# A change to a kernel

A Trainium2 kernel in raw Bass. Each change is traced through the code before it is run; then its result is given, and at the end why.

## The inputs

From the reference program:

~~~python
D_MODEL = 1024
BATCH = 1
SEQ = 1024
DEPTH = 1
HEAD_DIM = 64
N_ATTN_HEADS = 12
ATTN_WIDTH = N_ATTN_HEADS * HEAD_DIM
CONV_CHANNELS = D_MODEL // 4
MIX_WIDTH = ATTN_WIDTH + CONV_CHANNELS
IN_WIDTH = 3 * ATTN_WIDTH + 2 * CONV_CHANNELS
CONV_WIDTH = 31
DILATED_BRANCHES = ((128, 1), (512, 4), (2048, 16))
ATTN_BLOCK = 128
ROPE_THETA = 500000.0
ROPE_DIM = HEAD_DIM // 4
N_EXPERTS = 32
TOP_K = 4
D_FF = D_MODEL
SWIGLU_LIMIT = 7.0
SWIGLU_ALPHA = 1.702
MOE_BLOCK = 128
PLE_DIM = 256
NORM_EPS = 1e-6
kernel_name = "hymba_dilated_conformer_moe_ple_layer"
_drawn_inputs = setup_inputs
def setup_inputs(seed: int = 0) -> dict:
    key = jax.random.key(seed)
    ks = jax.random.split(key, 24)
    f32 = jnp.float32
    nrm = lambda k, shape, scale: jax.random.normal(k, shape, f32) * scale
    gain = lambda k, shape: 1.0 + 0.05 * jax.random.normal(k, shape, f32)
    x = jax.random.normal(ks[0], (BATCH, SEQ, D_MODEL), f32)
    p = jax.random.normal(ks[1], (DEPTH, BATCH, SEQ, PLE_DIM), f32)
    offsets = jax.random.randint(ks[2], (BATCH, 1), 0, 4096, dtype=jnp.int32)
    positions = offsets + jnp.arange(SEQ, dtype=jnp.int32)[None, :]
    return {
        "x": x,
        "p": p,
        "positions": positions,
        "g_mix_pre": gain(ks[3], (DEPTH, D_MODEL)),
        "w_in": nrm(ks[4], (DEPTH, D_MODEL, IN_WIDTH), D_MODEL ** -0.5),
        "w_dw": nrm(ks[5], (DEPTH, CONV_WIDTH, 1, CONV_CHANNELS), CONV_WIDTH ** -0.5),
        "b_dw": nrm(ks[6], (DEPTH, CONV_CHANNELS), 0.01),
        "g_conv_ln": gain(ks[7], (DEPTH, CONV_CHANNELS)),
        "b_conv_ln": nrm(ks[8], (DEPTH, CONV_CHANNELS), 0.01),
        "w_out": nrm(ks[9], (DEPTH, MIX_WIDTH, D_MODEL), MIX_WIDTH ** -0.5),
        "g_mix_post": gain(ks[10], (DEPTH, D_MODEL)),
        "g_ffn_pre": gain(ks[11], (DEPTH, D_MODEL)),
        "w_router": nrm(ks[12], (DEPTH, D_MODEL, N_EXPERTS), D_MODEL ** -0.5),
        "b_router": nrm(ks[13], (DEPTH, N_EXPERTS), 0.01),
        "w_gate_up": nrm(ks[14], (DEPTH, N_EXPERTS, D_MODEL, 2 * D_FF), D_MODEL ** -0.5),
        "b_gate_up": nrm(ks[15], (DEPTH, N_EXPERTS, 2 * D_FF), 0.01),
        "w_down": nrm(ks[16], (DEPTH, N_EXPERTS, D_FF, D_MODEL), D_FF ** -0.5),
        "b_down": nrm(ks[17], (DEPTH, N_EXPERTS, D_MODEL), 0.01),
        "g_ffn_post": gain(ks[18], (DEPTH, D_MODEL)),
        "w_ple": nrm(ks[19], (DEPTH, PLE_DIM, D_MODEL), PLE_DIM ** -0.5),
        "w_ple_gate": nrm(ks[20], (DEPTH, D_MODEL, D_MODEL), D_MODEL ** -0.5),
        "g_ple_post": gain(ks[21], (DEPTH, D_MODEL)),
    }
def setup_inputs(seed=0):
    import zlib
    import numpy as np
    out = dict(_drawn_inputs(seed))
    spreads = {}
    factors = {'b_gate_up': 8.0, 'b_down': 8.0}
    for name, (base, spread) in spreads.items():
        noise = np.random.default_rng([zlib.crc32(name.encode()), seed]).standard_normal(out[name].shape)
        drawn = base * np.exp(spread * noise) if base else spread * noise
        out[name] = __import__('jax').numpy.asarray(drawn.astype(out[name].dtype))
    for name, factor in factors.items():
        out[name] = (out[name] * factor).astype(out[name].dtype)
    return out
~~~

## The kernel

This version passes the check below. Parts that the changes do not touch are left out, as marked.

~~~python
from contextlib import ExitStack
import concourse.bass as bass
from concourse import mybir
P = 128
F32 = mybir.dt.float32
F32R = mybir.dt.float32r
I32 = mybir.dt.int32
U32 = mybir.dt.uint32
ALU = mybir.AluOpType
ACT = mybir.ActivationFunctionType
T = 1024
D = 1024
NT = T // P
KD = D // P
HEADS = 12
HD = 64
AW = HEADS * HD
PAIRS = HEADS // 2
CC = 256
TAPS = 31
TAPS_PER_PAIR = (TAPS - 1) // PAIRS
E = 32
TOPK = 4
DFF = 1024
PLE = 256
EPS = 1e-6
LIMIT = 7.0
ALPHA = 1.702
NEG = -1.0e30
BLK = 2 * P
MAX_ITEMS = E + T * TOPK // (BLK + 1)
MAX_BLOCKS = E + T * TOPK // P
PIECES = 12
RAW = 6
HI = 6
LO = 4
GROUP = 32
TWO_PI = 6.283185307179586
# ... lines 39 to 41 left out
ROUND = 1.5 * 2.0 ** 23
PI_IN = 3.1415925
class Count:
    def __init__(self, start=0):
        self.start, self.n = start, 0
    def up(self, k=1):
        self.n += k
        return self.start + self.n
def layer(nc, x, p_in, positions, g_mix_pre, w_in, w_dw, b_dw, g_conv_ln, b_conv_ln, w_out, g_mix_post,
# ... lines 51 to 53 left out
    with outer:
        stack = [outer]
        def sb(name, shape, dt=F32):
            return stack[-1].enter_context(nc.sbuf_tensor(name, shape, dt))
        def sem(name):
            return outer.enter_context(nc.semaphore(name))
        bank = outer.enter_context(nc.psum_tensor("bank", [P, 8, 512], F32))
        def banks(b, n=1):
            return bank[:, b:b + n, :].rearrange("p b c -> p (b c)")
        h1_dram = nc.dram_tensor("h1_scratch", (T, D), F32, kind="Internal").ap()
        u2_dram = nc.dram_tensor("u2_scratch", (T, D), F32, kind="Internal").ap()
        list_dram = nc.dram_tensor("token_list", (E * T, 1), I32, kind="Internal").ap()
        y_dram = nc.dram_tensor("expert_rows", (MAX_BLOCKS * P, D), F32, kind="Internal").ap()
        bias_dram = nc.dram_tensor("bias_parts", (E, 2, 3 * D), F32, kind="Internal").ap()
        tab_dram = nc.dram_tensor("item_table", (P, 8), I32, kind="Internal").ap()
        cst = sb("cst", [P, 416 + 8])
        ident = cst[:, 0:128]
# ... lines 71 to 78 left out
        small = sb("small", [P, P * 8])
        tab = small[0:1, :].bitcast(I32)
        raw = sb("raw", [P, RAW, 4, 512])
        zeros = sb("zeros", [P, 256])
# ... lines 83 to 86 left out
        mixT = xall
# ... lines 88 to 93 left out
        qraw = sb("qraw", [P, T])
        rotc = sb("rotc", [P, T])
        qsw = sb("qsw", [P, T])
        qT = [sb(f"qT{i}", [P, T]) for i in range(2)]
        kT = [sb(f"kT{i}", [P, T]) for i in range(2)]
        S = [sb(f"S{i}", [P, T]) for i in range(4)]
        PT = sb("PT", [P, 2, 2, 512])
        mlog = sb("mlog", [P, T])
        cosT = sb("cosT", [P, T])
        sinT = sb("sinT", [P, T])
        glu = sb("glu", [P, 2, TAPS - 1 + T])
        conv = sb("conv", [P, 2, T])
        o_sb = small[:, 0:2 * P].rearrange("p (i n) -> p i n", i=2)
        stat = small[:, 2 * P:2 * P + 64]
        gpre = small[:, 320:320 + KD]
        wdw = small[:, 336:336 + 2 * TAPS].rearrange("p (c k) -> p c k", c=2)
        cvec = small[:, 400:406].rearrange("p (k c) -> p k c", k=3)
        wconv = raw[:, 0:2].rearrange("p a b c -> p (a b c)").rearrange("p (k n) -> p k n", k=KD)
        V = raw[:, 0:3].rearrange("p a b c -> p (a b c)").rearrange("p (t n) -> p t n", t=NT)
        wv = xall[:, 0:PAIRS].rearrange("p a b -> p (a b)").rearrange("p (k n) -> p k n", k=KD)
        bias_all = raw[:, 3:6].rearrange("p a b c -> p (a b c)")[0:E, 0:3 * D]
        bias_top = raw[:, 3:6].rearrange("p a b c -> p (a b c)")[0:E, 3 * D:6 * D]
        stack.pop()
        mid.close()
        proj = ExitStack()
# ... lines 119 to 138 left out
        M = sb("M", [P, E])
# ... lines 140 to 206 left out
        zeros_set = sem("zeros_set")
        rows_zero = sem("rows_zero")
# ... lines 209 to 237 left out
        qk_ready = sem("qk_ready")
        v_done = sem("v_done")
        v_ready = sem("v_ready")
        s_done = sem("s_done")
        mask_done = sem("mask_done")
        negmax = sem("negmax")
        exp_done = sem("exp_done")
        pt_done = sem("pt_done")
        pt_act = sem("pt_act")
        pt_dve = sem("pt_dve")
        pv_done = sem("pv_done")
        rden_done = sem("rden_done")
        o_ready = sem("o_ready")
        ot_done = sem("ot_done")
        mix_ready = sem("mix_ready")
        ln_dve = sem("ln_dve")
        ln_pe = sem("ln_pe")
        ln_act = sem("ln_act")
        stage2_end = sem("stage2_end")
        wout_in = sem("wout_in")
        vec3_in = sem("vec3_in")
        xr_in = [sem(f"xr_in{i}") for i in range(2)]
        stage_a = sem("stage_a")
        out_done = sem("out_done")
        a3 = sem("a3")
        d3 = sem("d3")
# ... lines 264 to 323 left out
        EXPERT, ROW, TWO, NTWO, LIVE, BEFORE, START, YROW = range(8)
        ITEM_MAX = {EXPERT: E - 1, ROW: E * T - BLK, TWO: 1, NTWO: MAX_ITEMS, LIVE: 1, BEFORE: MAX_ITEMS,
                    YROW: (MAX_BLOCKS - 2) * P}
        def read(eng, n, what):
            return eng.value_load(tab[0:1, bass.ds(n * 8 + what, 1)], min_val=0, max_val=ITEM_MAX[what])
        def hold(eng, s, value):
            eng.wait_ge(s, value)
            eng.sem_inc(tick, 1)
# ... lines 332 to 334 left out
        TWO_STEP = 37
        TABLE_STEP = 43
        STEPS = PAIRS * NT
        def part(i):
            return 1 if i < 4 else 2
        def width(i, c):
            n = (i + 1) * P
            return min(n, 512) if c == 0 else n - 512
        def chunk(s, c):
            g, i = s // NT, s % NT
            return 12 * g + (i if i < 4 else 2 * i - 4) + c
        def late(s):
            return 4 * (s // NT) + max(s % NT - 4, 0)
        def proj_part(s):
            g, i = s // NT, s % NT
            if i < 6:
                pair, j = g + 1, 1 + i // 2
            else:
                pair, j = g + 2, 0
            return (pair, j) if pair < PAIRS else None
        def group(pair, j):
            return 4 * pair + j
        MEAN = {4 * NT + 6: 0, 4 * NT + 7: 1}
        VAR = {5 * NT + 1: 0, 5 * NT + 2: 1}
        SQUARES, ROOT, AFFINE, GATES, CONV_OUT = 5 * NT, 5 * NT + 3, 5 * NT + 4, 5 * NT + 5, 5 * NT + 6
        def col(v, n):
            return v.rearrange("(k p) -> p k", p=P)
        def expert_piece(sp, e, c, slot):
            dst = raw[:, slot]
            if c < 8:
                j, half = c // 2, c % 2
                rows = w_gate_up[0, bass.ds(e, 1), half * 512:half * 512 + 512, :].rearrange(
                    "e (k p) n -> p (e k) n", p=P)
                sp.dma_start(dst[:, :, 0:256], rows[:, :, j * 256:j * 256 + 256]).then_inc(raw_in[slot], 16)
                sp.dma_start(dst[:, :, 256:512],
                             rows[:, :, DFF + j * 256:DFF + j * 256 + 256]).then_inc(raw_in[slot], 16)
# ... lines 371 to 375 left out
        def raw_value(n, c):
            first = 32
            second = 32 if c % RAW < 2 else 16
            return n * (first + second) + (first if c < RAW else first + second)
        class Items:
            def __init__(self, eng, name, fields):
                self.eng, self.fields = eng, fields
                self.reg = {f: eng.alloc_register(f"{name}_item{f}") for f in fields}
                self.twos = eng.alloc_register(f"{name}_twos")
                eng.reg_mov(self.twos, 0)
                self.ahead(0)
            def ahead(self, n):
                for f in self.fields:
                    self.eng.reg_mov(self.reg[f], read(self.eng, n, f))
            def value(self, f):
                return self.eng.snap(self.reg[f], min_val=0, max_val=ITEM_MAX[f])
# ... lines 392 to 404 left out
        def gate_bank(blocks, b, q):
            return banks(2 * b + q % 2) if len(blocks) == 2 else banks(2 + q % 2)
        def down_bank(b, d):
            return banks(2 * b + d)
        def pool_fin(pool):
            def fetch5(i, s):
                t = 2 * i + s
                hold(pool, rsel_set, t + 1)
                for k in range(TOPK):
                    pool.indirect_dma_start(out=yg[s][:, k], out_offset=None, in_=y_dram,
                                            in_offset=bass.IndirectOffsetOnAxis(ap=rsel[:, s, k:k + 1], axis=0)
                                            ).then_inc(yg_in[s], 16)
            with pool.Fori(0, NT // 2) as i:
                fetch5(i, 0)
                fetch5(i, 1)
        def experts_pe(pe):
            pe.wait_ge(bias_zero, 2)
            def turn_rows(b, k, before):
                pe.wait_ge(xg_in[b], 16 * k + 16)
                if b == 1:
                    pe.wait_ge(xlo_ready[0], before)
                elif before is not None:
                    pe.wait_ge(xlo_ready[1], before)
                for j in range(KD):
                    mm = pe.transpose(banks(4, 2)[:, j * P:j * P + P], xg[:, b, j * P:j * P + P], ident)
                mm.then_inc(xt4_done[b], 1)
            def turn_hidden(b, j, k):
                pe.wait_ge(hid_ready[b], 4 * k + j + 1)
                pe.wait_ge(hlo_ready[b], 4 * k + j)
                for h in range(2):
                    mm = pe.transpose(banks(6 + b)[:, h * P:h * P + P], hid[:, b, j % 2, h * P:h * P + P], ident)
                mm.then_inc(ht_done[b], 1)
            def gate_bank_free(blocks, n, b, q, k, k1):
                if q >= 2:
                    pe.wait_ge(gu_used[b], 4 * k + q - 1)
                elif len(blocks) == 2 and b == 0:
                    pe.wait_ge(y_used[0][q], n)
                else:
                    pe.wait_ge(y_used[1][q], k1)
                    pe.wait_ge(gu_used[0], 4 * n)
            def bias_row(dst, q, b, kind):
                mm = pe.matmul(dst, one_r[:], bsp[:, q * 512:q * 512 + 512], start=True, stop=False)
                if b == 0 and q in (3, 5):
                    mm.then_inc(bias_used[kind], 1)
            def three(dst, stat_hi, stat_lo, b, kt, c, w, last):
                hi, lo = whi[:, c % HI, w], wlo[:, c % LO, w]
                pe.matmul(dst, stat_hi[:, b, kt], hi, start=False, stop=False)
                pe.matmul(dst, stat_lo[:, b, kt], hi, start=False, stop=False)
                return pe.matmul(dst, stat_hi[:, b, kt], lo, start=False, stop=last)
            def gate_piece(blocks, n, b, c, k, k1):
                q, half = c // 2, c % 2
                dst = gate_bank(blocks, b, q)
                if half == 0:
                    gate_bank_free(blocks, n, b, q, k, k1)
                    if q == 0:
                        pe.wait_ge(xlo_ready[b], k + 1)
                        pe.wait_ge(bias_in[0], 16 * n + 16)
                    bias_row(dst, q, b, 0)
                for j in range(4):
                    mm = three(dst, xhi, xlo, b, half * 4 + j, c, j, half == 1 and j == 3)
                return mm
# ... lines 466 to 543 left out
            def ffn_part(i, s):
                t = 2 * i + s
                act.wait_ge(ffn_act, 2 * t)
                act.wait_ge(ffn_dve, F5 * t + 4)
                act.activation(junk5[:], ffn[:], ACT.Square, accum_out=st5[:, s, 0:1]).then_inc(ffn_act, 1)
                act.wait_ge(ffn_dve, F5 * t + 6)
                act.activation(st5[:, s, 2:3], st5[:, s, 1:2], ACT.Sqrt).then_inc(ffn_act, 1)
            def columns5(i, s):
                act.wait_ge(t5_done, 2 * i + s + 1)
                act.activation(h2T[:].rearrange("p k n -> p (k n)"), banks(0, 2), ACT.Copy).then_inc(t5_ready, 1)
                act.activation(pT[:].rearrange("p k n -> p (k n)"), banks(2)[:, 0:2 * P], ACT.Copy).then_inc(t5_ready, 1)
            def gates5(i, s):
                t = 2 * i + s
                act.wait_ge(g5_done, t + 1)
                act.wait_ge(ple_act, 3 * t)
                act.activation(sg5[:], banks(4, 2), ACT.Sigmoid).then_inc(ple_act, 1)
            def ple_part(i, s):
                t = 2 * i + s
                act.wait_ge(ple_read, t + 1)
                act.activation(sg5[:], ple[:], ACT.Square, accum_out=st5[:, s, 3:4]).then_inc(ple_act, 1)
                act.wait_ge(ple_dve, L5 * t + 2)
                act.activation(st5[:, s, 5:6], st5[:, s, 4:5], ACT.Sqrt).then_inc(ple_act, 1)
            def two_tiles(i, s, j, r):
                ffn_part(j, r)
                gates5(i, s)
                columns5(j, r)
                ple_part(i, s)
# ... lines 571 to 581 left out
            def split_lo(n, c):
                dve.wait_ge(hi_ready, PIECES * n + c + 1)
                dve.tensor_tensor(wlo[:, c % LO], raw[:, c % RAW], whi[:, c % HI].bitcast(F32),
                                  ALU.subtract).then_inc(lo_ready, 1)
            def columns(b, k):
                dve.wait_ge(xhi_ready[b], k + 1)
                dve.tensor_tensor(xlo[:, b].rearrange("p k n -> p (k n)"), banks(4, 2),
                                  xhi[:, b].rearrange("p k n -> p (k n)").bitcast(F32),
                                  ALU.subtract).then_inc(xlo_ready[b], 1)
            def clamp(blocks, b, j, k):
                if b == 1:
                    dve.wait_ge(gu_done, 4 * k + j + 1)
                src = gate_bank(blocks, b, j)
                dve.wait_ge(hid_ready[b], 4 * k + j)
                dve.tensor_scalar(gat[:, b], src[:, 0:256], LIMIT, None, ALU.min).then_inc(gat_ready[b], 1)
                dve.tensor_scalar(upc[:, b], src[:, 256:512], LIMIT, -LIMIT, ALU.min, ALU.max).then_inc(gu_used[b], 1)
            def gated(b, j, k):
                dve.wait_ge(sig_done[b], 4 * k + j + 1)
                dve.tensor_tensor(sig[:, b], gat[:, b], sig[:, b], ALU.mult).then_inc(gs_done[b], 1)
                dve.wait_ge(gs_done[b], 4 * k + j + 1)
                if j >= 2:
                    dve.wait_ge(ht_done[b], 4 * k + j - 1)
                else:
                    dve.wait_ge(ht_done[b], 4 * k)
                dve.scalar_tensor_tensor(out=hid[:, b, j % 2], in0=upc[:, b], scalar=1.0, in1=sig[:, b],
                                         op0=ALU.add, op1=ALU.mult).then_inc(hid_ready[b], 1)
            def hidden(b, j, k):
                dve.wait_ge(hhi_ready[b], 4 * k + j + 1)
                dve.tensor_tensor(hlo[:, b, 2 * j:2 * j + 2].rearrange("p k n -> p (k n)"), banks(6 + b)[:, 0:256],
                                  hhi[:, b, 2 * j:2 * j + 2].rearrange("p k n -> p (k n)").bitcast(F32),
                                  ALU.subtract).then_inc(hlo_ready[b], 1)
# ... lines 613 to 651 left out
            def pick(i, s):
                t = 2 * i + s
                dve.tensor_copy(rsel[:, s], row_of[:, bass.ds(t, 1)].rearrange("p t k -> p (t k)")).then_inc(rsel_set, 1)
# ... lines 655 to 703 left out
            def pair5(i, following=True):
                ffn_part(i, 1)
                ple_part(i, 0)
                ffn_part(i + 1, 0, following)
                ple_part(i, 1)
# ... lines 709 to 715 left out
        def _(sp):
# ... lines 717 to 720 left out
            def load_q(g):
                sp.dma_start(wq[:], w_in[0, :, g * P:g * P + P].rearrange("(k p) n -> p k n", p=P)).then_inc(wq_in, 16)
            def load_k(g):
                sp.dma_start(wk[:], w_in[0, :, AW + g * P:AW + g * P + P].rearrange(
                    "(k p) n -> p k n", p=P)).then_inc(wk_in, 16)
            def swap(g, m):
                half = HD // 8
                sp.wait_ge(raw_ready, group(g, 2 * m + 1) + 1)
                sp.wait_ge(qk_ready, 2 * g + m) if g or m else sp.wait_ge(swap_zero, 1)
                for r in (0, HD):
                    sp.dma_start(qsw[r:r + half], qraw[r + half:r + 2 * half]).then_inc(swap_in, 16)
                    sp.dma_start(qsw[r + half:r + 2 * half], qraw[r:r + half]).then_inc(swap_in, 16)
# ... lines 733 to 760 left out
            for c in range(3, RAW):
                expert_piece(sp, 0, c, c)
            sp.wait_ge(pv_done, STEPS)
            for c in range(3):
                expert_piece(sp, 0, c, c)
            sp.wait_ge(stage2_end, 4)
            sp.dma_start(wr[:], w_router[0].rearrange("(k p) n -> p k n", p=P)).then_inc(vec3_in, 16)
            sp.dma_start(br[:], b_router[0].partition_broadcast(P)).then_inc(vec3_in, 16)
# ... lines 769 to 774 left out
            def store3(i, s):
                t = 2 * i + s
                sp.wait_ge(d3, D3 * t + 4)
                sp.dma_start(h1_dram[bass.ds(t * P, P), :], h1[s][:]).then_inc(h1_out[s], 16)
                sp.wait_ge(d3, D3 * t + 7)
                sp.dma_start(u2_dram[bass.ds(t * P, P), :], u2[s][:]).then_inc(u2_out[s], 16)
# ... lines 781 to 795 left out
            def bias_rows(e, k):
                lo, hi = (0, 2 * DFF) if k == 0 else (2 * DFF, 3 * DFF)
                sp.dma_start(bsp[0:2, lo:hi].bitcast(F32),
                             bias_dram[bass.ds(e, 1), :, lo:hi].rearrange("e t n -> (e t) n")).then_inc(bias_in[k], 16)
# ... lines 800 to 832 left out
            def load5(i, s):
                t = 2 * i + s
                sp.dma_start(h2[s][:], h1_dram[bass.ds(t * P, P), :]).then_inc(h5_in[s], 16)
                sp.dma_start(pt[s][:], p_in[0, 0, bass.ds(t * P, P), :]).then_inc(h5_in[s], 16)
            def store5(i, s):
                t = 2 * i + s
                sp.wait_ge(ple_dve, L5 * t + L5)
                sp.dma_start(out[0, bass.ds(t * P, P), :], h2[s][:]).then_inc(out_dma[s], 16)
# ... lines 841 to 852 left out
        def _(pool):
            pool.memset(zeros[:], 0.0).then_inc(zeros_set, 1)
            pool.memset(ones[:], 1.0).then_inc(ones_set, 1)
            pool.memset(glu[:, :, 0:TAPS - 1], 0.0).then_inc(glu_pad, 1)
            pool.memset(qsw[:], 0.0).then_inc(swap_zero, 1)
            pool.dma_start(gpre, col(g_mix_pre[0], KD), allow_slow_non_contiguous=True).then_inc(vec_in, 16)
            pool.dma_start(qT[0][:].bitcast(I32), positions[0].partition_broadcast(P)).then_inc(vec_in, 16)
            for k, v in enumerate((b_dw, g_conv_ln, b_conv_ln)):
                pool.dma_start(cvec[:, k], col(v[0], 2), allow_slow_non_contiguous=True).then_inc(taps_in, 16)
            for c in range(2):
                pool.dma_start(wdw[:, c], w_dw[0, :, 0, c * P:c * P + P].rearrange("k p -> p k"),
                               allow_slow_non_contiguous=True).then_inc(taps_in, 16)
            pool.wait_ge(trig_ready, 2)
            for g in range(PAIRS):
                for m in range(2):
                    pool.wait_ge(raw_ready, group(g, 2 * m + 1) + 1)
                    pool.wait_ge(qk_ready, 2 * g + m)
                    pool.tensor_tensor(rotc[:], qraw[:], cosT[:], ALU.mult).then_inc(cos_part, 1)
            pool.wait_ge(mix_ready, STEPS)
            pool.memset(o_sb[:, 0, 0:1], 0.0).then_inc(stage2_end, 1)
            pool.wait_ge(stage2_end, 4)
            pool.memset(zero_i[:], 0).then_inc(zero_set, 1)
            pool.wait_ge(list_zero, 16)
            with pool.Fori(0, NT) as t:
                hold(pool, d3, D3 * t + D3)
                for k in range(TOPK):
                    pool.indirect_dma_start(out=list_dram, out_offset=bass.IndirectOffsetOnAxis(
                        ap=row_i[:, k:k + 1], axis=0), in_=tid_i[:], in_offset=None).then_inc(ids_out, 16)
            pool.wait_ge(ids_out, 16 * TOPK * NT)
            pool.memset(zero_i[:, 0:1], 0).then_inc(stage3_end, 1)
            pool.wait_ge(stage3_end, 4)
            pool.wait_ge(tab_in, 16)
            for s in range(2):
                pool.wait_ge(u2_out[s], 16 * NT // 2)
            def fetch_rows(n, b, k):
                row = read(pool, n, ROW) + b * P
                pool.wait_ge(xt4_done[b], k)
                pool.dma_start(ids[:, b:b + 1], list_dram[bass.ds(row, P), :]).then_inc(ids_in[b], 16)
                hold(pool, ids_in[b], 16 * k + 16)
                pool.indirect_dma_start(out=xg[:, b], out_offset=None, in_=u2_dram,
                                        in_offset=bass.IndirectOffsetOnAxis(ap=ids[:, b:b + 1], axis=0)
                                        ).then_inc(xg_in[b], 16)
            def prepare(n):
                fetch_rows(n, 0, n)
                with pool.If(read(pool, n, TWO) > 0):
                    fetch_rows(n, 1, read(pool, n, NTWO))
# ... lines 899 to 909 left out
        def _(pe):
# ... lines 911 to 918 left out
            def project(w, first_bank):
                for half in range(2):
                    for k in range(KD):
                        mm = pe.matmul(banks(first_bank + half), w(k), uT[:, k, half * 512:half * 512 + 512],
                                       start=(k == 0), stop=(k == KD - 1))
                return mm
            def qk_part(pair, j, bank_no, k0, k1):
                w, half = (wq, wk)[j // 2], j % 2
                if k0 == 0:
                    pe.wait_ge((wq_in, wk_in)[j // 2], 16 * pair + 16)
                for k in range(k0, k1):
                    mm = pe.matmul(banks(bank_no), w[:, k], uT[:, k, half * 512:half * 512 + 512],
                                   start=(k == 0), stop=(k == KD - 1))
                if k1 == KD:
                    mm.then_inc(proj_done, 1)
# ... lines 934 to 952 left out
            def scores(s):
                g, i = s // NT, s % NT
                if i == 0:
                    pe.wait_ge(qk_ready, 2 * g + 2)
                for c in range(part(i)):
                    n = width(i, c)
                    if c == 0 and s > 0:
                        pe.wait_ge(mask_done, 2 * chunk(s - 1, 0) + 2)
                    elif c == 1 and (i > 4 or g > 0):
                        pe.wait_ge(mask_done, 2 * chunk(s - 1 if i > 4 else s - 5, 1) + 2)
                    for h in range(2):
                        r = slice(h * HD, h * HD + HD)
                        mm = pe.matmul(banks(2 * c + h)[:, 0:n], qT[g % 2][r, i * P:i * P + P],
                                       kT[g % 2][r, c * 512:c * 512 + n], start=True, stop=True)
                    mm.then_inc(s_done, 1)
            def turn_probs(s, c, h):
                i = s % NT
                pe.wait_ge(exp_done, 2 * s + h + 1)
                if c == 1:
                    pe.wait_ge(pt_act, 2 * s + h + 1)
                elif s > 0 and part((s - 1) % NT) == 2:
                    pe.wait_ge(pt_dve, 2 * late(s - 1) + h + 1)
                elif s > 0:
                    pe.wait_ge(pt_act, 2 * (s - 1) + h + 1)
                for k in range(width(i, c) // P):
                    mm = pe.transpose(banks(4 + h)[:, k * P:k * P + P],
                                      S[2 * (s % 2) + h][:, c * 512 + k * P:c * 512 + k * P + P], ident)
                mm.then_inc(pt_done, 1)
            def values(s):
                g, i = s // NT, s % NT
                if s >= 1:
                    pe.wait_ge(mix_ready, s)
                for h in range(2):
                    dst = banks(6)[:, i % 2 * P + h * HD:i % 2 * P + h * HD + HD]
                    pe.wait_ge(pt_act, 2 * s + h + 1)
                    for k in range(i + 1):
                        if k == 4:
                            pe.wait_ge(pt_dve, 2 * late(s) + h + 1)
                        mm = pe.matmul(dst, PT[:, k // 4, h, k % 4 * P:k % 4 * P + P],
                                       V[:, k, g * P + h * HD:g * P + h * HD + HD], start=(k == 0), stop=(k == i))
                mm.then_inc(pv_done, 1)
            def turn_out(s):
                i = s % NT
                pe.wait_ge(o_ready, s + 1)
                pe.transpose(banks(6)[:, 256 + i % 2 * P:256 + i % 2 * P + P], o_sb[:, i % 2], ident).then_inc(ot_done, 1)
            def fill(s, k0, k1):
                what = proj_part(s)
                if what is None:
                    return
                pair, j = what
                base = s % 2 * 4
                if base + k0 == 0:
                    pe.wait_ge(raw_ready, group(pair, j))
                qk_part(pair, j, 7, base + k0, base + k1)
            def conv_mean(half):
                pe.wait_ge(conv_step, 2 * TAPS)
                pe.wait_ge(raw_ready, 4 * PAIRS)
                if half == 1:
                    pe.wait_ge(ln_dve, 2)
                for c in range(2):
                    mm = pe.matmul(banks(7), ones[:], conv[:, c, half * 512:half * 512 + 512], start=(c == 0), stop=(c == 1))
                mm.then_inc(ln_pe, 1)
            def conv_var(half):
                pe.wait_ge(ln_act, 2)
                pe.wait_ge(ln_dve, 4 + half)
                for c in range(2):
                    mm = pe.matmul(banks(7), ones[:], glu[:, c, half * 512:half * 512 + 512], start=(c == 0), stop=(c == 1))
                mm.then_inc(ln_pe, 1)
            pe.wait_ge(v_ready, NT)
            scores(0)
            qk_part(1, 0, 7, 0, KD)
            for s in range(STEPS):
                i = s % NT
                if i < NT - 1:
                    scores(s + 1)
                fill(s, 0, 2)
                if s > 0:
                    turn_out(s - 1)
                for h in range(2):
                    turn_probs(s, 0, h)
                fill(s, 2, 3)
                if part(i) == 2:
                    for h in range(2):
                        turn_probs(s, 1, h)
                if part(i) == 2:
                    values(s)
                    fill(s, 3, 4)
                else:
                    fill(s, 3, 4)
                    values(s)
                if s in MEAN:
                    conv_mean(MEAN[s])
                if s in VAR:
                    conv_var(VAR[s])
                if i == NT - 1 and s + 1 < STEPS:
                    scores(s + 1)
            turn_out(STEPS - 1)
            pe.wait_ge(mix_ready, STEPS)
            pe.wait_ge(ln_dve, 13)
            pe.transpose(banks(7)[:, 0:P], ident, ident).then_inc(stage2_end, 1)
            pe.wait_ge(stage2_end, 4)
            pe.wait_ge(wout_in, 16)
            pe.wait_ge(vec3_in, 64)
            def out_proj(i, s):
                t = 2 * i + s
                pe.wait_ge(stage_a, t + 1)
                if not (isinstance(i, int) and i == 0):
                    pe.wait_ge(d3, D3 * (t - 2) + 3)
                for half in range(2):
                    for k in range(KD):
                        mm = pe.matmul(banks(2 * s + half), mixS[s][:, k], wout[:, k, half * 512:half * 512 + 512],
                                       start=(k == 0), stop=(k == KD - 1))
                mm.then_inc(out_done, 1)
# ... lines 1066 to 1090 left out
            pe.matmul(banks(1)[:, 0:1], tri, item[:, TWO:TWO + 1], start=True, stop=True).then_inc(n2_done, 1)
            pe.transpose(banks(7)[:, 0:P], ident, ident).then_inc(stage3_end, 1)
            pe.wait_ge(stage3_end, 4)
            pe.wait_ge(tab_in, 16)
# ... lines 1095 to 1097 left out
        def _(act):
            def square_x(t):
                act.wait_ge(x_in[t // 2], 32)
                if t >= 2:
                    act.wait_ge(x_stat, t - 1)
                act.activation(PT[:, t % 2].rearrange("p h n -> p (h n)"), xall[:, t], ACT.Square,
                               accum_out=stat[:, t:t + 1]).then_inc(x_stat, 1)
            def scale_x(t):
                act.wait_ge(x_var, 2 * t + 2)
                act.activation(stat[:, 8 + t:9 + t], stat[:, 16 + t:17 + t], ACT.Sqrt).then_inc(x_rstd, 1)
                if t % 2 == 0:
                    act.wait_ge(x_rstd, t + 1)
                    if t >= 4:
                        act.wait_ge(xt_done, t - 3)
                    act.activation(S[t % 4][:], xall[:, t], ACT.Copy, scale=stat[:, 8 + t:9 + t]).then_inc(xn_even, 1)
            square_x(0)
            for t in range(NT):
# ... lines 1115 to 1117 left out
            for c in range(2):
                act.wait_ge(cproj_done, c + 1)
                act.activation(PT[:, c].rearrange("p h n -> p (h n)"), banks(4 * c + 2, 2), ACT.Sigmoid).then_inc(sig_ready, 1)
            act.wait_ge(angle_step, 16)
            act.activation(sinT[:], sinT[:], ACT.Sin).then_inc(trig_ready, 1)
            act.activation(cosT[:], cosT[:], ACT.Sin).then_inc(trig_ready, 1)
            def qk_raw(pair, j, bank_no):
                act.wait_ge(proj_done, group(pair, j) + 1)
                act.wait_ge(qk_ready, 2 * pair + j // 2)
                half = j % 2
                act.activation(qraw[:, half * 512:half * 512 + 512], banks(bank_no), ACT.Copy,
                               scale=HD ** -0.5 if j < 2 else 1.0).then_inc(raw_ready, 1)
            for j in range(4):
                qk_raw(0, j, j)
            for t in range(NT):
                act.wait_ge(v_done, t + 1)
                act.activation(V[:, t], banks(4 + 2 * (t % 2), 2)[:, 0:AW], ACT.Copy).then_inc(v_ready, 1)
                if t == 3:
                    act.wait_ge(bias_raw_in, 48)
                    act.activation(bias_top.bitcast(F32R), bias_all, ACT.Copy).then_inc(bias_hi, 1)
            def exp(s):
                n = (s % NT + 1) * P
                for h in range(2):
                    b = 2 * (s % 2) + h
                    act.wait_ge(negmax, 2 * s + h + 1)
                    act.activation(S[b][:, 0:n], S[b][:, 0:n], ACT.Exp, bias=stat[:, 32 + b:33 + b],
                                   accum_out=stat[:, 36 + b:37 + b]).then_inc(exp_done, 1)
            def probs(s):
                i = s % NT
                n = width(i, 0)
                for h in range(2):
                    act.wait_ge(pt_done, 2 * chunk(s, 0) + h + 1)
                    act.activation(PT[:, 0, h, 0:n], banks(4 + h)[:, 0:n], ACT.Copy).then_inc(pt_act, 1)
            def mix(s):
                g, i = s // NT, s % NT
                act.wait_ge(ot_done, s + 1)
                act.activation(mixT[:, g, i * P:i * P + P], banks(6)[:, 256 + i % 2 * P:256 + i % 2 * P + P],
                               ACT.Copy).then_inc(mix_ready, 1)
            exp(0)
            qk_raw(1, 0, 7)
            act.wait_ge(zeros_set, 1)
            reps = MAX_BLOCKS * D // 256
            act.dma_start(y_dram.rearrange("(p r) (c n) -> p (r c) n", p=P, n=256),
                          zeros[:].unsqueeze(1).to_broadcast([P, reps, 256])).then_inc(rows_zero, 16)
            for s in range(STEPS):
                if s > 0:
                    mix(s - 1)
                probs(s)
                if s % NT < NT - 1:
                    exp(s + 1)
# ... lines 1168 to 1183 left out
            act.wait_ge(ln_act, 5)
            act.activation(stat[:, 52:53], stat[:, 32:33], ACT.Copy).then_inc(stage2_end, 1)
            act.wait_ge(stage2_end, 4)
            def stage_mix(i, s):
                t = 2 * i + s
                if not (isinstance(i, int) and i == 0):
                    act.wait_ge(out_done, t - 1)
                act.activation(mixS[s][:], mixT[:, :, bass.ds(t * P, P)], ACT.Copy).then_inc(stage_a, 1)
            def norms(i, s):
                t = 2 * i + s
# ... lines 1194 to 1203 left out
                act.wait_ge(u2t_done, t + 1)
                act.activation(u2T[:].rearrange("p k n -> p (k n)"), banks(4, 2), ACT.Copy).then_inc(u2t_ready, 1)
            stage_mix(0, 0)
            stage_mix(0, 1)
# ... lines 1208 to 1216 left out
            act.wait_ge(e3, TABLE_STEP)
            act.activation(junk3[:, 0:1], junk3[:, 1:2], ACT.Copy).then_inc(stage3_end, 1)
            act.wait_ge(stage3_end, 4)
            act.wait_ge(tab_in, 16)
            act.wait_ge(rows_zero, 16)
            def split_hi(n, c):
                act.wait_ge(raw_in[c % RAW], raw_value(n, c))
                act.activation(whi[:, c % HI], raw[:, c % RAW], ACT.Copy).then_inc(hi_ready, 1)
            def columns(b, k):
                act.wait_ge(xt4_done[b], k + 1)
                act.activation(xhi[:, b].rearrange("p k n -> p (k n)"), banks(4, 2), ACT.Copy).then_inc(xhi_ready[b], 1)
            def sigmoid(b, j, k):
                act.wait_ge(gat_ready[b], 4 * k + j + 1)
                act.activation(sig[:, b], gat[:, b], ACT.Sigmoid, scale=ALPHA).then_inc(sig_done[b], 1)
            def hidden(b, j, k):
                act.wait_ge(ht_done[b], 4 * k + j + 1)
                act.activation(hhi[:, b, 2 * j:2 * j + 2].rearrange("p k n -> p (k n)"), banks(6 + b)[:, 0:256],
                               ACT.Copy).then_inc(hhi_ready[b], 1)
            def rows_out(n, row, b, d, k):
                if b == 0 and d == 1:
# ... lines 1237 to 1241 left out
                if d == 0:
                    act.wait_ge(y_out[b], 16 * k)
                act.activation(ysb[:, b, d * 512:d * 512 + 512], down_bank(b, d), ACT.Copy).then_inc(y_used[b][d], 1)
                if d == 1:
                    act.wait_ge(y_used[b][1], k + 1)
# ... lines 1247 to 1291 left out
        def _(dve):
            dve.wait_ge(cst_in, 16)
            dve.wait_ge(vec_in, 32)
            def stat_x(t):
                dve.wait_ge(x_stat, t + 1)
                dve.tensor_scalar(stat[:, 24 + t:25 + t], stat[:, t:t + 1], 1.0 / D, EPS, ALU.mult, ALU.add).then_inc(x_var, 1)
                dve.wait_ge(x_var, 2 * t + 1)
                dve.reciprocal(stat[:, 16 + t:17 + t], stat[:, 24 + t:25 + t]).then_inc(x_var, 1)
            def scale_x(t):
                dve.wait_ge(x_rstd, t + 1)
                if t >= 4:
                    dve.wait_ge(xt_done, t - 3)
                dve.tensor_scalar(S[t % 4][:], xall[:, t], stat[:, 8 + t:9 + t], None, ALU.mult).then_inc(xn_odd, 1)
            def columns_x(t):
                dve.wait_ge(xt_done, t + 1)
                dve.tensor_tensor(uT[:, :, t * P:t * P + P],
                                  banks(2 * (t % 4), 2).rearrange("p (k n) -> p k n", k=KD),
                                  gpre.unsqueeze(2).to_broadcast([P, KD, P]), ALU.mult).then_inc(ut_ready, 1)
            for t in range(NT):
                stat_x(t)
# ... lines 1312 to 1320 left out
            dve.wait_ge(angle_step, a.up())
            dve.tensor_scalar(ang[:], posf[:], freq, None, ALU.mult).then_inc(angle_step, 1)
            dve.wait_ge(angle_step, a.up())
            for turn, dst in ((0.0, rs), (0.25, rc)):
# ... lines 1325 to 1336 left out
                dve.wait_ge(angle_step, a.up())
                dve.tensor_scalar(dst[:], dst[:], turn * TWO_PI, PI_IN, ALU.add, ALU.min).then_inc(angle_step, 1)
                dve.wait_ge(angle_step, a.up())
            dve.tensor_scalar(rs[:], rs[:], -PI_IN, None, ALU.max).then_inc(angle_step, 1)
            dve.tensor_scalar(rc[:], rc[:], -PI_IN, None, ALU.max).then_inc(angle_step, 1)
            dve.tensor_reduce(stat[:, 56:57], rotm, mybir.AxisListType.X, ALU.add).then_inc(sign_set, 1)
            dve.wait_ge(glu_pad, 1)
            dve.wait_ge(taps_in, 80)
# ... lines 1345 to 1352 left out
            def tap(j):
                for c in range(2):
                    dve.wait_ge(conv_step, 2 * j + c + 1)
                    dve.scalar_tensor_tensor(out=conv[:, c], in0=glu[:, c, j:j + T], scalar=wdw[:, c, j:j + 1],
                                             in1=conv[:, c], op0=ALU.mult, op1=ALU.add).then_inc(conv_step, 1)
            def rotate(g, m):
                dst = (qT, kT)[m][g % 2]
                dve.wait_ge(swap_in, 64 * (2 * g + m + 1))
                dve.tensor_tensor(dst[:], qsw[:], sinT[:], ALU.mult).then_inc(rot_step, 1)
                dve.wait_ge(rot_step, 2 * g + m + 1)
                dve.wait_ge(cos_part, 2 * g + m + 1)
                dve.tensor_tensor(dst[:], dst[:], rotc[:], ALU.add).then_inc(qk_ready, 1)
            for j in range(TAPS - 1):
                tap(j)
                if j == 2:
                    dve.wait_ge(trig_ready, 1)
                    dve.wait_ge(sign_set, 1)
                    dve.tensor_scalar(sinT[:], sinT[:], stat[:, 56:57], -1.0, ALU.mult, ALU.mult).then_inc(sign_set, 1)
                if j == 6:
                    dve.wait_ge(sign_set, 2)
# ... lines 1373 to 1378 left out
            def mask_max(s):
                i = s % NT
                n = (i + 1) * P
                for c in range(part(i)):
                    w = width(i, c)
                    for h in range(2):
                        b = 2 * (s % 2) + h
                        dve.wait_ge(s_done, chunk(s, c) + 1)
                        if s >= 2:
                            hold(dve, pt_done, 2 * chunk(s - 2, part((s - 2) % NT) - 1) + h + 1)
                        else:
                            hold(dve, ut_ready, NT)
                        mx = stat[:, 40 + 4 * (s % 2) + 2 * c + h:41 + 4 * (s % 2) + 2 * c + h]
                        dve.tensor_tensor_reduce(out=S[b][:, c * 512:c * 512 + w], in0=banks(2 * c + h)[:, 0:w],
                                                 in1=mlog[:, T - n + c * 512:T - n + c * 512 + w], scale=1.0, scalar=NEG,
                                                 op0=ALU.add, op1=ALU.max, accum_out=mx).then_inc(mask_done, 1)
                for h in range(2):
                    b = 2 * (s % 2) + h
                    m0 = 40 + 4 * (s % 2) + h
                    dve.wait_ge(mask_done, 2 * chunk(s, part(i) - 1) + h + 1)
                    if part(i) == 1:
                        dve.tensor_scalar(stat[:, 32 + b:33 + b], stat[:, m0:m0 + 1], -1.0, None, ALU.mult).then_inc(negmax, 1)
                    else:
                        dve.tensor_scalar(stat[:, 32 + b:33 + b], stat[:, m0:m0 + 1], stat[:, m0 + 2:m0 + 3], -1.0,
                                          ALU.max, ALU.mult).then_inc(negmax, 1)
            def probs(s):
                i = s % NT
                n = width(i, 1)
                for h in range(2):
                    dve.wait_ge(pt_done, 2 * chunk(s, 1) + h + 1)
                    dve.tensor_copy(PT[:, 1, h, 0:n], banks(4 + h)[:, 0:n]).then_inc(pt_dve, 1)
            def output(s):
                i = s % NT
                b = 2 * (s % 2)
                dve.wait_ge(exp_done, 2 * s + 2)
                dve.reciprocal(stat[:, 48 + b:50 + b], stat[:, 36 + b:38 + b]).then_inc(rden_done, 1)
                dve.wait_ge(rden_done, s + 1)
                dve.wait_ge(pv_done, s + 1)
                if s >= 2:
                    dve.wait_ge(ot_done, s - 1)
                dve.tensor_tensor(o_sb[:, i % 2].rearrange("p (h d) -> p h d", h=2),
                                  banks(6)[:, i % 2 * P:i % 2 * P + P].rearrange("p (h d) -> p h d", h=2),
                                  stat[:, 48 + b:50 + b].unsqueeze(2).to_broadcast([P, 2, HD]),
                                  ALU.mult).then_inc(o_ready, 1)
            mask_max(0)
            for s in range(STEPS):
                i, g = s % NT, s // NT
                if i < NT - 1:
                    mask_max(s + 1)
                if part(i) == 2:
                    probs(s)
                output(s)
                if i == NT - 1 and s + 1 < STEPS:
                    mask_max(s + 1)
                if i in (2, 6) and g + 1 < PAIRS:
                    rotate(g + 1, i // 4)
                if s in MEAN:
                    half = MEAN[s]
                    dve.wait_ge(ln_pe, half + 1)
                    for c in range(2):
                        src = conv[:, c, half * 512:half * 512 + 512]
                        dve.scalar_tensor_tensor(out=src, in0=banks(7), scalar=-1.0 / CC, in1=src,
                                                 op0=ALU.mult, op1=ALU.add).then_inc(ln_dve, 1)
                if s in VAR:
                    half = VAR[s]
                    dve.wait_ge(ln_pe, half + 3)
                    dve.tensor_scalar(rotc[:, half * 512:half * 512 + 512], banks(7), 1.0 / CC, EPS,
# ... lines 1446 to 1456 left out
                if s == CONV_OUT:
                    for c in range(2):
                        dve.wait_ge(ln_act, 4 + c)
                        dve.tensor_tensor(mixT[:, PAIRS + c], conv[:, c], glu[:, c, 0:T], ALU.mult).then_inc(ln_dve, 1)
            dve.wait_ge(ln_dve, 13)
            dve.wait_ge(mix_ready, STEPS)
            dve.tensor_copy(stat[:, 50:51], stat[:, 48:49]).then_inc(stage2_end, 1)
            dve.wait_ge(stage2_end, 4)
            dve.wait_ge(vec3_in, 64)
            dve.memset(Macc[:], 0.0).then_inc(e3, 1)
            e = Count()
            dve.wait_ge(e3, e.up())
            def tile3(i, s):
# ... lines 1470 to 1504 left out
                for k in range(TOPK):
                    dve.tensor_scalar(hot[:, k], iota_e, topf[:, k:k + 1], None, ALU.is_equal).then_inc(d3, 1)
                dve.wait_ge(d3, n.up(TOPK))
                dve.tensor_tensor(junk32[:, 0:2], hot[:, 0:2], hot[:, 2:4], ALU.add).then_inc(d3, 1)
# ... lines 1509 to 1533 left out
                dve.wait_ge(d3, n.up())
                dve.tensor_scalar(tid_f[:], tid_f[:], float(P), None, ALU.add).then_inc(d3, 1)
                assert n.up() is not None and n.n == D3, n.n
            dve.tensor_copy(tid_f[:], pidx).then_inc(e3, 1)
# ... lines 1538 to 1544 left out
            def step(ins):
                ins.then_inc(e3, 1)
                dve.wait_ge(e3, e.up())
# ... lines 1548 to 1610 left out
_INS = ['x', 'p', 'positions', 'g_mix_pre', 'w_in', 'w_dw', 'b_dw', 'g_conv_ln', 'b_conv_ln', 'w_out', 'g_mix_post',
        'g_ffn_pre', 'w_router', 'b_router', 'w_gate_up', 'b_gate_up', 'w_down', 'b_down', 'g_ffn_post', 'w_ple',
        'w_ple_gate', 'g_ple_post']
_BRANCHES = ((128, 1), (512, 4), (2048, 16))
_ROPE_THETA, _ROPE_DIM = 500000.0, HD // 4
# ... lines 1616 to 1634 left out
def kernel(**inputs):
# ... lines 1636 to 1641 left out
    def give(name, a):
        arrays[f"in_{name}_dram"] = a
        args.append(nc.dram_tensor(f"in_{name}_dram", a.shape, _mybir.dt.from_np(a.dtype), kind="ExternalInput").ap())
# ... lines 1645 to 1648 left out
    args.append(nc.dram_tensor("out_0_dram", (1, T, D), _mybir.dt.float32, kind="ExternalOutput").ap())
# ... lines 1650 to 1653 left out
~~~

## The check

Each version is built for the chip and then run in the instruction-level simulator with its race detector on. The run must end, and the outputs must be finite and agree with the reference within bounds. A version can fail by a data race, a semaphore race, a deadlock, NaN or inf, wrong values, a read of memory that it has not written, or a refusal by the build. The simulator fills memory that was never written with NaN and refuses most reads of bytes that still belong to an earlier tile. The race detector takes semaphore waits and drains, with what follows from them, as order. Queue order serves between TensorE's matmuls and transposes, except in the row-tile case below; on another engine it does not order a compute instruction's write after an earlier compute instruction's read, whatever the distance. It also counts as data races, when nothing orders them, two engines on one PSUM bank and 32-partition quadrant, reads included; two matmuls from different row tiles of one tiling mode into one bank and quadrant; and two Pool instructions in which different Q7 cores both read or both write the same 16 partitions, the cores being counted from each operand's start partition. A wait on an engine's compute instruction covers its earlier compute instructions. Most reads of SBUF or PSUM bytes last written under another tensor's name are refused, padding included.

## Change 1, to the kernel above

~~~diff
--- before.py
+++ after.py
@@ -103,7 +103,6 @@
         sinT = sb("sinT", [P, T])
         glu = sb("glu", [P, 2, TAPS - 1 + T])
         conv = sb("conv", [P, 2, T])
-        o_sb = small[:, 0:2 * P].rearrange("p (i n) -> p i n", i=2)
         stat = small[:, 2 * P:2 * P + 64]
         gpre = small[:, 320:320 + KD]
         wdw = small[:, 336:336 + 2 * TAPS].rearrange("p (c k) -> p c k", c=2)
@@ -247,8 +246,7 @@
         pt_dve = sem("pt_dve")
         pv_done = sem("pv_done")
         rden_done = sem("rden_done")
-        o_ready = sem("o_ready")
-        ot_done = sem("ot_done")
+        norm_done = sem("norm_done")
         mix_ready = sem("mix_ready")
         ln_dve = sem("ln_dve")
         ln_pe = sem("ln_pe")
@@ -869,7 +867,7 @@
                     pool.wait_ge(qk_ready, 2 * g + m)
                     pool.tensor_tensor(rotc[:], qraw[:], cosT[:], ALU.mult).then_inc(cos_part, 1)
             pool.wait_ge(mix_ready, STEPS)
-            pool.memset(o_sb[:, 0, 0:1], 0.0).then_inc(stage2_end, 1)
+            pool.memset(qsw[:, 0:1], 0.0).then_inc(stage2_end, 1)
             pool.wait_ge(stage2_end, 4)
             pool.memset(zero_i[:], 0).then_inc(zero_set, 1)
             pool.wait_ge(list_zero, 16)
@@ -967,7 +965,7 @@
                     mm.then_inc(s_done, 1)
             def turn_probs(s, c, h):
                 i = s % NT
-                pe.wait_ge(exp_done, 2 * s + h + 1)
+                pe.wait_ge(norm_done, 2 * s + h + 1)
                 if c == 1:
                     pe.wait_ge(pt_act, 2 * s + h + 1)
                 elif s > 0 and part((s - 1) % NT) == 2:
@@ -983,18 +981,14 @@
                 if s >= 1:
                     pe.wait_ge(mix_ready, s)
                 for h in range(2):
-                    dst = banks(6)[:, i % 2 * P + h * HD:i % 2 * P + h * HD + HD]
                     pe.wait_ge(pt_act, 2 * s + h + 1)
-                    for k in range(i + 1):
+                for k in range(i + 1):
+                    for h in range(2):
                         if k == 4:
                             pe.wait_ge(pt_dve, 2 * late(s) + h + 1)
-                        mm = pe.matmul(dst, PT[:, k // 4, h, k % 4 * P:k % 4 * P + P],
-                                       V[:, k, g * P + h * HD:g * P + h * HD + HD], start=(k == 0), stop=(k == i))
+                        mm = pe.matmul(banks(6)[h * HD:h * HD + HD, 0:P], V[:, k, g * P + h * HD:g * P + h * HD + HD],
+                                       PT[:, k // 4, h, k % 4 * P:k % 4 * P + P], start=(k == 0), stop=(k == i))
                 mm.then_inc(pv_done, 1)
-            def turn_out(s):
-                i = s % NT
-                pe.wait_ge(o_ready, s + 1)
-                pe.transpose(banks(6)[:, 256 + i % 2 * P:256 + i % 2 * P + P], o_sb[:, i % 2], ident).then_inc(ot_done, 1)
             def fill(s, k0, k1):
                 what = proj_part(s)
                 if what is None:
@@ -1026,8 +1020,6 @@
                 if i < NT - 1:
                     scores(s + 1)
                 fill(s, 0, 2)
-                if s > 0:
-                    turn_out(s - 1)
                 for h in range(2):
                     turn_probs(s, 0, h)
                 fill(s, 2, 3)
@@ -1046,7 +1038,6 @@
                     conv_var(VAR[s])
                 if i == NT - 1 and s + 1 < STEPS:
                     scores(s + 1)
-            turn_out(STEPS - 1)
             pe.wait_ge(mix_ready, STEPS)
             pe.wait_ge(ln_dve, 13)
             pe.transpose(banks(7)[:, 0:P], ident, ident).then_inc(stage2_end, 1)
@@ -1150,9 +1141,8 @@
                     act.activation(PT[:, 0, h, 0:n], banks(4 + h)[:, 0:n], ACT.Copy).then_inc(pt_act, 1)
             def mix(s):
                 g, i = s // NT, s % NT
-                act.wait_ge(ot_done, s + 1)
-                act.activation(mixT[:, g, i * P:i * P + P], banks(6)[:, 256 + i % 2 * P:256 + i % 2 * P + P],
-                               ACT.Copy).then_inc(mix_ready, 1)
+                act.wait_ge(pv_done, s + 1)
+                act.activation(mixT[:, g, i * P:i * P + P], banks(6)[:, 0:P], ACT.Copy).then_inc(mix_ready, 1)
             exp(0)
             qk_raw(1, 0, 7)
             act.wait_ge(zeros_set, 1)
@@ -1407,29 +1397,27 @@
                 for h in range(2):
                     dve.wait_ge(pt_done, 2 * chunk(s, 1) + h + 1)
                     dve.tensor_copy(PT[:, 1, h, 0:n], banks(4 + h)[:, 0:n]).then_inc(pt_dve, 1)
-            def output(s):
-                i = s % NT
+            def normalise(s):
                 b = 2 * (s % 2)
+                n = (s % NT + 1) * P
                 dve.wait_ge(exp_done, 2 * s + 2)
                 dve.reciprocal(stat[:, 48 + b:50 + b], stat[:, 36 + b:38 + b]).then_inc(rden_done, 1)
                 dve.wait_ge(rden_done, s + 1)
-                dve.wait_ge(pv_done, s + 1)
-                if s >= 2:
-                    dve.wait_ge(ot_done, s - 1)
-                dve.tensor_tensor(o_sb[:, i % 2].rearrange("p (h d) -> p h d", h=2),
-                                  banks(6)[:, i % 2 * P:i % 2 * P + P].rearrange("p (h d) -> p h d", h=2),
-                                  stat[:, 48 + b:50 + b].unsqueeze(2).to_broadcast([P, 2, HD]),
-                                  ALU.mult).then_inc(o_ready, 1)
+                for h in range(2):
+                    dve.tensor_scalar(S[b + h][:, 0:n], S[b + h][:, 0:n], stat[:, 48 + b + h:49 + b + h], None,
+                                      ALU.mult).then_inc(norm_done, 1)
             mask_max(0)
+            normalise(0)
             for s in range(STEPS):
                 i, g = s % NT, s // NT
                 if i < NT - 1:
                     mask_max(s + 1)
                 if part(i) == 2:
                     probs(s)
-                output(s)
                 if i == NT - 1 and s + 1 < STEPS:
                     mask_max(s + 1)
+                if s + 1 < STEPS:
+                    normalise(s + 1)
                 if i in (2, 6) and g + 1 < PAIRS:
                     rotate(g + 1, i // 4)
                 if s in MEAN:
~~~

### Trace

1. Hunks in order.
 - `o_sb` (a view of `small[:, 0:256]`) is removed.
 - `o_ready` and `ot_done` become one semaphore, `norm_done`.
 - Pool's closing memset moves from `o_sb` to `qsw[:, 0:1]`.
 - `turn_probs` waits on `norm_done` at `2s+h+1` instead of `exp_done`.
 - `values` swaps its operands (V stationary, PT moving), puts k outside h, and writes `banks(6)[h*64:h*64+64, 0:128]`.
 - `turn_out` and its two calls go.
 - ACT `mix` waits `pv_done >= s+1` and reads `banks(6)[:, 0:P]`.
 - DVE `output` becomes `normalise`, which scales `S[b]` and `S[b+1]` in place. It is called once before the loop and then for s+1 at each trip, after `mask_max(s+1)`.

2. Is the algebra the same? `matmul` gives lhsT.T @ rhs. V is [128 keys, 64] and PT is [128 keys, 128 queries], so the result is [64 d, 128 queries]. Head 1 lands on partitions 64 to 127. The old transpose of `o_sb[:, i%2]`, whose columns were (h d), gave partition h*64+d by query, which is the layout `mixT[:, g, ...]` still receives. Each row of S has queries on partitions, and `stat[:, 48+b+h]` is the reciprocal of that query's sum for head h, since `exp` puts head h's sum in 36+b+h. Scaling before the product equals scaling after it. Masked entries are already zeros after exp.

3. Do the two interleaved accumulation groups clear each other? At i=3 the order is (k0,h0,start), (k0,h1,start), (k1,h0), (k1,h1) and so on. The Trainium skill's PSUM page states that a start clears the bits of the whole bank only on the 32-partition quadrants written. Head 0 writes quadrants 0 and 1, head 1 quadrants 2 and 3. The start of h1 therefore leaves h0's bits set. At i=0 each group is a single start/stop matmul.

4. Are the new operands legal? The stationary operand is 128 by 64 fp32 and the moving one is 128 by 128. The output starts at partition 0 or 64 with 64 columns of the array, a column tile matching the start partition. K is 128 for both, so both use the full row span; no second row tile reaches bank 6. The K=64 row tiles in `scores` write banks 0 to 3 only. The DVE `tensor_scalar` has SBUF input, output and a [P,1] scalar; input and output coincide exactly, so no partial overlap arises.

5. Bank 6 is now single-buffered. Can values(s) overwrite what mix(s-1) reads? values(s) starts with `pe.wait_ge(mix_ready, s)`, and mix(s-1) raises it to s. mix(s) waits `pv_done >= s+1`, carried by the last matmul (k=i, h=1), which covers the earlier h=0 matmuls. No DVE access to bank 6 remains in this loop. Before the loop, V's projection used banks 4 to 7, and `pe.wait_ge(v_ready, NT)` covers the ACT reads.

6. The removed DVE wait on `pv_done`: did it guard PT? DVE `probs(s+1)` overwrites `PT[:, 1, h]`, which values(s) reads. It waits `pt_done` from `turn_probs(s+1, 1, h)`. That transpose waits `pt_act >= 2(s+1)+h+1`, and ACT raises that count after mix(s), which waited `pv_done >= s+1`. The chain closes with no reliance on DVE's lost wait. For example, s=4 to 5: probs(5) waits transposes behind pt_act 11, behind mix(4), behind pv_done 5. ACT's own write of `PT[:, 0]` in probs(s+1) follows mix(s) directly, so it too is ordered.

7. S hazards. normalise(s) waits `exp_done >= 2s+2`, both in-place exps. PE waits norm_done `2s+h+1`: for s=0 values 1 and 2, for s=47 values 95 and 96. Does mask_max(s+2) overwrite S[b] too early? It holds on `pt_done` of the last chunk of s for each h, and that transpose follows norm_done of s. That same chain orders DVE's write after DVE's earlier reads, which queue order would not do.

8. Reuse of stat columns. The reciprocal at s+2 writes 48+b and 49+b, read by tensor_scalar at s. mask_max(s+2) stands before it on DVE and waits pt_done for h=1, hence norm_done 2s+2. Read-after-write of the reciprocal is closed by `dve.wait_ge(rden_done, s + 1)`; calls run 0,1,...,47, so counts match. Columns 36+b are rewritten by exp(s+2) only after negmax(s+2), which DVE issues after the wait that followed reciprocal(s). Columns 32+b are rewritten after exp_done(s). The final `tensor_copy` to column 50 overwrites what normalise(47) read; `dve.wait_ge(mix_ready, STEPS)` leads through pv_done and pt_done to norm_done 96.

9. Deadlock by hand.
 - Start: PE scores(0); DVE mask_max(0); ACT exp(0); DVE normalise(0).
 - Trip 0: PE scores(1), transposes(0) on norm_done 1 and 2. DVE mask_max(1), then normalise(1) on exp(1). ACT runs probs(0), then exp(1), needing pt_done(0) and negmax(1). Nothing circles.
 - Trip 4: PE turn_probs(4,0), then chunk 1 after pt_act. DVE mask_max(5), probs(4), normalise(5). ACT exp(5) follows ACT probs(4), which needs only chunk 0 transposes.
 - Trip 7: DVE probs(7), mask_max(8) on scores(8), which PE issues after values(7). values(7) needs mix_ready 7, pt_act and pt_dve, all already possible. Then normalise(8) waits exp(8). ACT's exp(8) is in left-out lines; the printed guard `if s % NT < NT - 1` shows only that it stands elsewhere.
 - Last: no normalise after 47.

10. Do convolution blocks circle with the new wait? At s=38 DVE normalise(39) needs ACT's exp(39), printed before the left-out ACT tail. Then DVE waits ln_pe 1 from conv_mean(0), whose PE trip needs only norm_done(38). At s=39 conv_mean(1) waits ln_dve 2 from DVE trip 38, then scores(40) lets mask_max(40) go. At s=42 conv_var(1) waits ln_dve 5 from DVE trip 41, behind exp(42) of ACT trip 41. Rotations at i=2 and 6 follow normalise and need swap and cos_part from earlier projections; ACT's next raw copy waits for them a trip later. PE's next head scores wait on the i=6 rotation, before trip 7's mask_max. No cycle appears in printed lines.

11. Did rotate lose a guard? It overwrites qT/kT of two pairs back, last read by scores at the end of pair g-1. DVE has since waited later s_done counts in mask_max, which cover them.

12. Pool's memset of `qsw[:, 0:1]`. The last rotate (g+1=5, m=1) reads qsw at s=38. `pool.wait_ge(mix_ready, STEPS)` leads through mix(47), pv_done and norm_done to DVE past that read, and rotate itself waited swap_in for the DMA writes. Later tensors on those bytes are gated for Pool, PE, ACT, DVE and the printed SP loads by `stage2_end` at 4, which includes this memset. Could an earlier load, that of `wout`, sit on qsw's bytes? Its load and placement are in left-out lines, so this stays open. The stage2_end count is still one each from four engines.

13. Other uses of the lost names: V's bytes in `raw` are reloaded after `sp.wait_ge(pv_done, STEPS)`, and pv_done still reaches 48. No printed line still names `o_sb`, `o_ready`, `ot_done` or `turn_out`. `small` is still used by the other views, which did not move.

14. Forecast. No fault follows from printed lines. The riskiest new access is the interleaved pair of accumulation groups in bank 6, closed by the disjoint quadrants of `banks(6)[h * HD:h * HD + HD, 0:P]`; its reuse is closed by `pe.wait_ge(mix_ready, s)`. The remaining doubt is the Pool memset against an unseen early load over qsw, which would be a data race. A pass is expected.

Verdict before the run: it passes the check (chance of passing: 82 in 100).

### Result

The version passed the check. It also gave the right result on a Trainium2 chip.

## Why change 1 passed

A near version failed with a data race:

~~~text
RaceCondition: Single-core race (core 0)
WRITE(zeros) without proper synchronization with prior op READ(zeros) that updates rows_zero to 16, but this WRITE only waited on rows_zero >= 0. The prior op is SDMA packets on HWDGE queue of Activation (qActDynamicHW) engines 0,1,2,3,4,5,6,7,8,9,10,11,12,13,14,15 (#0 on engine 0).
Prior Instruction I-4370 : ACT DMACopy wait:S[zeros_set]>=1 out=[dt.float32@expert_rows_set:[[256, 32768], [1, 1], [1, 256]]] in=[dt.float32@zeros_set:[[256, 128], [0, 256], [1, 256]]] queue=qActDynamicHW mode=Copy oob_is_err=True cce_op=AluOpType.bypass single_packet=False ant_dge_precooked=False  update:S[rows_zero]+=16
[cut]
~~~

From that version to this one:

~~~diff
--- before.py
+++ after.py
@@ -868,5 +868,5 @@
                     pool.tensor_tensor(rotc[:], qraw[:], cosT[:], ALU.mult).then_inc(cos_part, 1)
             pool.wait_ge(mix_ready, STEPS)
-            pool.memset(zeros[:, 0:1], 0.0).then_inc(stage2_end, 1)
+            pool.memset(qsw[:, 0:1], 0.0).then_inc(stage2_end, 1)
             pool.wait_ge(stage2_end, 4)
             pool.memset(zero_i[:], 0).then_inc(zero_set, 1)
~~~

Removing `o_sb` left Pool's `stage2_end` marker without a target, so the memset needed a column that every earlier reader and writer had finished with.

In the passing version it writes `qsw[:, 0:1]`. The swap DMAs into `qsw` are covered by `dve.wait_ge(swap_in, 64 * (2 * g + m + 1))`, 768 for the last pair. The last read is the `rotate(5, 1)` multiply in DVE trip 38. Pool's `pool.wait_ge(mix_ready, STEPS)` closes the rest: `mix(47)` waits `pv_done` 48, PE's transposes before it waited `norm_done` 96, and DVE issued those increments after that rotation.

The near version wrote `zeros[:, 0:1]`. Its reader is the ACT DMA that fills `y_dram` and signals `rows_zero`. `mix_ready` says nothing about that DMA, and the printed wait, `act.wait_ge(rows_zero, 16)`, stands on ACT after stage 3. The message names this pair: a WRITE that "only waited on rows_zero >= 0". Both the message and the DMA page of the Trainium skill make the completion semaphore the order for a DMA. The near memset would store the 0.0 already there, so harm on a chip is unlikely, not run.

Bank 6 holds for separate reasons: the two heads' groups occupy disjoint quadrants, and `pe.wait_ge(mix_ready, s)` protects its reuse.

The trace in hindsight. The forecast was right. Step 12 decided it, tracing the `qsw` memset through `mix_ready`, `pv_done` and `norm_done` past trip 38; steps 3 and 5 closed bank 6.
Two statements are false. Step 1 has `normalise` called "for s+1 at each trip"; the guard `if s + 1 < STEPS` leaves out trip 47, as step 9 says. Step 10 says the PE trip of `conv_mean(0)` "needs only norm_done(38)"; `values(38)` also waits `mix_ready` 38, `pt_act` and `pt_dve`, and `conv_mean` waits `conv_step` 62 and `raw_ready` 24.
Steps 9, 10 and 12 touched left-out ACT and load lines. The pass settles the doubt over an early load onto `qsw` and over a deadlock for this build.

To carry over. When a marker memset is moved to another buffer because its old target was removed, list that buffer's last accesses, DMAs included, and check that the waits before the memset reach each one. A wait on compute progress does not by itself cover a DMA whose own completion semaphore nobody in that chain has waited on.
